# A change to a kernel

A Trainium2 kernel in raw Bass. Each change is traced through the code before it is run; then its result is given, and at the end why.

## The inputs

From the reference program:

~~~python
D_MODEL = 1024
BATCH = 1
SEQ = 256
DEPTH = 2
N_MIXERS = 4
Q_BLOCK = 128
GATHER_CHUNK = 16
MAX_POS_OFFSET = 4096
MLA_HEADS = 8
MLA_NOPE = 128
MLA_ROPE = 64
MLA_V = 128
MLA_Q_RANK = 256
MLA_KV_RANK = 256
ROPE_BASE = 10000.0
MOBA_HEADS = 8
MOBA_HD = 128
MOBA_BLOCK = 256
MOBA_TOPK = 3
NSA_HEADS = 8
NSA_GROUPS = 2
NSA_HD = 128
NSA_CMP_LEN = 32
NSA_CMP_STRIDE = 16
NSA_SEL_BLOCK = 64
NSA_SEL_TOPN = 16
NSA_WINDOW = 512
NSA_FORCE_BONUS = 100.0
SB_HEADS = 8
SB_HD = 128
D_FF = 2816
CONV_W = 3
LN_EPS = 1e-5
RMS_EPS = 1e-6
NEG = -1e30
TINY = 1e-30
DEEPNORM_ALPHA = (2 * DEPTH) ** 0.25
DEEPNORM_BETA = (8 * DEPTH) ** -0.25
HEAD_DIM = 64
A_Q_HEADS = 8
A_KV_HEADS = 2
A_GROUP = A_Q_HEADS // A_KV_HEADS
WINDOW = 128
BLOCK = 128
B_HEADS = 8
A_WIDTH = A_Q_HEADS * HEAD_DIM
A_KV_WIDTH = A_KV_HEADS * HEAD_DIM
B_WIDTH = B_HEADS * HEAD_DIM
ATTN_WIDTH = A_WIDTH + B_WIDTH
ATTN_IN = sum(ATTN_SPLITS)
REL_BUCKETS = 32
REL_MAX_EXACT = 16
REL_MAX_DIST = 128
LRU_BLOCKS = 8
def setup_inputs(seed=0):
    out = dict(first_inputs(seed))
    for name, value in second_inputs(seed + 1).items():
        if name != "x":
            out[name + "_2"] = value
    return out
def setup_inputs(seed=0):
    import zlib
    import numpy as np
    out = dict(_drawn_inputs(seed))
    spreads = {}
    factors = {'ffn_conv_b': 8.0,
     'mla_q_norm': 8.0,
     'mla_kv_norm': 8.0,
     'rel_bias_2': 8.0,
     'norm_g_2': 7.186,
     'ada_b_2': 3.603,
     'attn_sinks_2': 64.0,
     'attn_b_f_2': 4.105,
     'lru_conv_b_2': 6.17,
     'lru_w_a_2': 3.219,
     'lru_b_a_2': 64.0,
     'lru_b_x_2': 33.728}
    for name, (base, spread) in spreads.items():
        noise = np.random.default_rng([zlib.crc32(name.encode()), seed]).standard_normal(out[name].shape)
        drawn = base * np.exp(spread * noise) if base else spread * noise
        out[name] = __import__('jax').numpy.asarray(drawn.astype(out[name].dtype))
    for name, factor in factors.items():
        out[name] = (out[name] * factor).astype(out[name].dtype)
    return out
~~~

## The kernel

This version passes the check below. Parts that the changes do not touch are left out, as marked.

~~~python
from contextlib import ExitStack
import numpy as np
import concourse.bass as bass
from concourse import mybir
P = 128
D = 1024
KT = D // P
S = 256
QB = S // P
DFF = 2816
FT = DFF // P
FI = FT // 2
HEADS = 8
NOPE, ROPE, VD = 128, 64, 128
MLA_RANK = 256
# ... lines 16 to 21 left out
CAUSAL = P + S
# ... lines 23 to 29 left out
ACT = mybir.ActivationFunctionType
AX = mybir.AxisListType
F32 = mybir.dt.float32
F32R = mybir.dt.float32r
I32 = mybir.dt.int32
RAW = 3
UNITS = 6
# ... lines 37 to 43 stand in the diff
VZ = 10
C_ID, C_SWAP32, C_SWAP64, C_DUP, C_DUPS = (i * P for i in range(5))
C_MASK = 5 * P
C_COL = C_MASK + CAUSAL
C_SELF, C_SEL1 = C_COL + 6, C_COL + 14
C_BUCKET = C_COL + 22
C_END = C_BUCKET + 2 * S
PB = [
    [("c", 8), ("c_2", 8), ("q_norm", 2), ("kv_norm", 2), ("norm_g", 16), ("final_g", 8), ("conv2_w", 32),
     ("conv2_b", 8), ("b_a", 8), ("b_x", 8), ("lam", 8)],
# ... lines 54 to 89 left out
def weight_stream(w):
    out = []
    def cols(key, src, n0, n=256, copies=1):
        out.append((key, [(src[:, n0:n0 + n].rearrange("(k p) c -> p k c", p=P), i * n) for i in range(copies)],
                    n * copies))
    def rows2(name, src):
        for m in range(4):
            out.append(((name, m), [(src[m * 256:(m + 1) * 256, :].rearrange("(k p) c -> p k c", p=P), 0)], D))
    def ffn(i):
        for it in range(FI + 1):
            if it < FI:
                cols(("ffa", i, it), w["ffn_w_in"][i], it * 256)
                cols(("ffb", i, it), w["ffn_w_in"][i], DFF + it * 256)
            if it:
                src = w["ffn_w_out"][i][(it - 1) * 256:it * 256, :]
                out.append((("ffo", i, it - 1), [(src.rearrange("(k p) c -> p k c", p=P), 0)], 1024))
    mla_in = w["mla_w_in"][0]
    cols(("mla_in", 0), mla_in, 0)
    cols(("mla_in", 1), mla_in, 256)
    cols(("mla_in", 2), mla_in, 512, 64)
    for j in range(2):
        for name, width in (("uq", 768), ("ukv", 1024)):
            src = w[f"mla_w_{name}"][0][:, j * width:(j + 1) * width]
            if name == "uq":
                src = src.rearrange("(k p) (h c) -> p k h c", p=P, h=4)
                out.append(((name, j), [(src[:, k:k + 1, :, a:b], at) for k in range(2)
                                        for a, b, at in ((0, NOPE, 0), (NOPE, NOPE + ROPE, 4 * NOPE))], width))
            else:
                out.append(((name, j), [(src.rearrange("(k p) c -> p k c", p=P), 0)], width))
    rows2("mla_o", w["mla_w_o"][0])
    ffn(0)
    for part in range(3):
        for m in range(4):
            cols(("moba_in", part * 4 + m), w["moba_w_in"][0], part * 1024 + m * 256)
# ... lines 124 to 126 left out
    cols(("a_kv", 0), ain, 512)
    cols(("f", 0), ain, 2304, 8, 2)
    for m in range(2):
        cols(("a_q", m), ain, m * 256)
    for m in range(2):
        cols(("b_q", m), ain, 768 + m * 256)
    for m in range(2):
        cols(("b_k", m), ain, 1280 + m * 256)
    for m in range(2):
        cols(("b_v", m), ain, 1792 + m * 256)
    for m in range(4):
        cols(("a_gate", m), ain, 2312 + m * 256)
    rows2("attn_o", w["attn_w_out_2"][0])
# ... lines 140 to 151 stand in the diff
    mod, ada = w["mod_w"], w["ada_w_2"]
    out = []
    def rows(g, parts):
        for k in range(KT):
            out.append((g, k, [(src[k * P:(k + 1) * P, a:b], at) for src, a, b, at in parts]))
    groups = [
        [(mod[0], 0, 2048, 0)], [(mod[0], 2048, 4096, 0)], [(mod[0], 4096, 5120, 0)], [(mod[0], 5120, 6144, 0)],
# ... lines 159 to 164 left out
    for g in range(len(groups)):
        rows(g, groups[g])
    return out
def build(nc, w, consts, out):
    chunks = weight_stream(w)
    chunk_of = {key: n for n, (key, _, _) in enumerate(chunks)}
    row_tiles = [2 if key[0] in ("uq", "ukv", "ffo", "mla_o", "moba_o", "attn_o", "lru_o") else KT
                 for key, _, _ in chunks]
    length = [k * width for k, (_, _, width) in zip(row_tiles, chunks)]
    mods = modulation_stream(w)
    NG = 1 + max(g for g, _, _ in mods)
    NU = 2 * len(chunks)
    def unit0(*key):
# ... lines 178 to 184 stand in the diff
    mod_landed, count = [], [0] * MODRAW
    for n, (_, _, parts) in enumerate(mods):
        if n in early:
            mod_landed.append(16)
        else:
            count[mod_slot[n]] += 16 * len(parts)
            mod_landed.append(count[mod_slot[n]])
    with ExitStack() as ctx:
# ... lines 193 to 195 left out
        def sem(name):
            if name not in sems:
                sems[name] = ctx.enter_context(nc.semaphore(name))
            return sems[name]
        raw = sb("raw", [P, RAW, 2 * UL])
# ... lines 201 to 203 left out
        h_hi = sb("h_hi", [P, KT * S], F32R)
        h_lo = sb("h_lo", [P, KT * S], F32R)
        o_hi = sb("o_hi", [P, KT * S], F32R)
        o_lo = sb("o_lo", [P, KT * S], F32R)
# ... lines 208 to 210 left out
        qz = sb("qz", [P, KT * S])
        kk = sb("kk", [P, 12 * S])
        vv = sb("vv", [P, 2 * 12 * P])
        of = sb("of", [P, KT * S])
        bias = sb("bias", [P, 8 * S])
        prob = sb("prob", [P, SD * CAUSAL])
        probT = sb("probT", [P, 2 * CAUSAL])
        cst = sb("cst", [P, C_BUCKET])
        cols = sb("cols", [P, 5 * P])
        modc = sb("modc", [P, NG * 16])
        lncol = sb("lncol", [P, 12 * KT])
# ... lines 222 to 231 left out
        bank = [ctx.enter_context(nc.psum_tensor(f"bank{i}", [P, 512], F32)) for i in range(8)]
        def tiles(t, a, b):
            return t[:, a * S:b * S]
# ... lines 235 to 242 left out
        def vtile(t, n, a=0, b=P):
            return vv[:, (t * 12 + n) * P + a:(t * 12 + n) * P + b]
        prow = kk[:, 0:5 * P]
        cos, sin, pos, angle = (tiles(bias, i, i + 1) for i in (0, 1, 6, 7))
        dist = bias[:, 2 * S:2 * S + CAUSAL]
        turns = bias[:, 4 * S:5 * S]
        pos_i = vv[:, 2048:2048 + S].bitcast(I32)
        alibi = [vv[:, (t * 12 + 8) * P:(t * 12 + 8) * P + CAUSAL] for t in range(2)]
# ... lines 251 to 257 left out
        modacc = [of[:, :] if g in (3, 5, 7) else kk[:, 8 * S:12 * S] if g == 2 else
                  vv[:, 8 * S:12 * S] if g == 10 else modsum[:, :] for g in range(NG)]
        mod_width = [max(sum(src.shape[1] for src, _ in parts) for h, _, parts in mods if h == g) for g in range(NG)]
        mod_end = [1 + max(n for n, (h, _, _) in enumerate(mods) if h == g) for g in range(NG)]
# ... lines 262 to 265 left out
        def qrows(t, h):
            return qz[:, t * D + 512 * h:t * D + 512 * h + 512]
        gain_row = [bias[:, 4 * S:8 * S], bias[:, 4 * S:8 * S], vv[:, 0:D], vv[:, 0:D]]
        offset_row = [vv[:, 0:D], kk[:, 8 * S:12 * S], vv[:, D:2 * D], vv[:, D:2 * D]]
        final_row = kk[:, 8 * S:12 * S]
        last_unit = [unit0("mla_o", 3) + 1, unit0("ffo", 0, FI - 1) + 1, unit0("moba_o", 3) + 1,
                     unit0("ffo", 1, FI - 1) + 1, unit0("attn_o", 3) + 1, unit0("lru_o", 3) + 1]
# ... lines 273 to 276 left out
        turn_index = {n: i for i, n in enumerate(sorted((0, 1, 2, 4, 5)))}
# ... lines 278 to 288 left out
        pcol = {}
        for b, rows in enumerate(PB):
            at = b * P
            for name, n in rows:
                pcol[name] = cols[:, at:at + n]
                at += n
        c_act = small[:, 0:16]
        lam8 = small[:, 16:24]
# ... lines 297 to 306 left out
        def raw_unit(u):
            n = u // 2
            half_len = length[n] // 2
            return raw[:, n % RAW, (u % 2) * half_len:(u % 2 + 1) * half_len]
        HEAD = {"mla": 0, "moba": 8, "swa": 16, "fgt": 24}
        SCALE = {"mla": (NOPE + ROPE) ** -0.5, "moba": 128 ** -0.5, "swa": HD2 ** -0.5, "fgt": HD2 ** -0.5}
        turn_keys = [("moba_in", i) for i in range(12)]
        turn_keys += [("a_kv", 0), ("f", 0)] + [(n, m) for n in ("a_q", "b_q", "b_k", "b_v") for m in range(2)]
# ... lines 315 to 320 stand in the diff
        @block.sync
        def _(sp):
            for i, name in enumerate(("c", "c_2")):
                sp.dma_start(prow[8 * i:8 * i + 8, 0:P],
                             w[name].rearrange("a (n q) -> (a n) q", q=P)).then_inc(sem("c_in"), 16)
            sp.dma_start(cst[:, C_ID:C_ID + P], consts[:, C_ID:C_ID + P]).then_inc(sem("ident_in"), 16)
            sp.dma_start(pos_i, w["positions"].broadcast_to([P, S])).then_inc(sem("pos_in"), 16)
            sp.dma_start(posq_i[:, :], w["positions"][0].rearrange("(t p) -> p t", p=P), allow_slow_non_contiguous=True).then_inc(sem("pos_in"), 16)
            sp.dma_start(cst[:, P:C_BUCKET], consts[:, P:C_BUCKET]).then_inc(sem("const_in"), 16)
            sp.dma_start(prob[0:BUCKETS + 1, 0:2 * S],
                         consts[0:BUCKETS + 1, C_BUCKET:C_END]).then_inc(sem("buckets_in"), 16)
            for n in early:
                sp.dma_start(early_slot(n), mods[n][2][0][0]).then_inc(sem(f"mod_early{n}"), 16)
            sp.dma_start(x[:, :].rearrange("p (t f) -> p t f", t=2),
                         w["x"][0].rearrange("(t p) f -> p t f", p=P)).then_inc(sem("x_in"), 16)
            sp.dma_start(sinks[:, :], w["attn_sinks_2"].broadcast_to([P, 8])).then_inc(sem("attn_in"), 16)
            for i in range(2):
                sp.dma_start(bf[8 * i:8 * i + 8, :], w["attn_b_f_2"].rearrange("a b -> b a"), allow_slow_non_contiguous=True).then_inc(
                    sem("attn_in"), 16)
            for n, (key, parts, width) in enumerate(chunks):
                if n < RAW:
                    sp.wait_ge(sem("mod_summed"), early[n] + 1)
                else:
                    sp.wait_ge(sem("w_lo_ready"), 2 * (n - RAW) + 2)
                dst = raw[:, n % RAW, 0:length[n]].rearrange("p (k c) -> p k c", c=width)
                rows = row_tiles[n] // 2
                for i, (src, at) in enumerate(parts):
# ... lines 348 to 353 stand in the diff
                                         src[:, j * rows:(j + 1) * rows]).then_inc(sem(f"w_in{n % RAW}_{j}"), 16)
            for t in range(2):
                for h in range(2):
                    sp.wait_ge(sem("out_rows"), 2 * t + h + 1)
                    sp.dma_start(out[0, t * P:(t + 1) * P, 512 * h:512 * h + 512], qrows(t, h)).then_inc(
                        sem("stored"), 16)
            sp.wait_ge(sem("stored"), 64)
        N_PARAM = sum(len(rows) for rows in PB) - 2
        @block.gpsimd
        def _(pool):
# ... lines 364 to 375 left out
            modulation(early[-1] + 1, KT)
# ... lines 377 to 379 left out
            modulation(KT, 4 * KT)
# ... lines 381 to 388 left out
            modulation(4 * KT, 7 * KT - 1)
            for h in range(2, HEADS):
                alibi_table(h)
                if h in (4, 7):
                    n = 7 * KT - 1 + (h - 4) // 3
                    modulation(n, n + 1)
            modulation(7 * KT + 1, 8 * KT)
# ... lines 396 to 399 left out
            pool.wait_ge(sem("q_rotated"), 2)
            for a in range(0, P, SKEW):
                src = bass.AP(ebias.tensor, P - 1 - a, [[CAUSAL - 1, SKEW], [SKEW * CAUSAL, 8], [1, S]])
                pool.dma_start(grid(bias[a:a + SKEW, :], 8), src).then_inc(sem("bias_in"), 16)
            modulation(8 * KT, 8 * KT + VZ)
            pool.wait_ge(sem("x_updated"), 4)
# ... lines 406 to 413 stand in the diff
        def _(pe):
            fold_n = [0]
            def start_unit(u):
                pe.wait_ge(sem("w_hi_ready"), u + 1)
                pe.wait_ge(sem("w_lo_ready"), u + 1)
            def feature_product(dst, u, cut, a_hi, a_lo, first, last):
                pe.matmul(dst, cut(hi(u)), a_hi, start=first, stop=False, skip_group_check=True)
                pe.matmul(dst, cut(hi(u)), a_lo, start=False, stop=False, skip_group_check=True)
                return pe.matmul(dst, cut(lo(u)), a_hi, start=False, stop=last, skip_group_check=True)
# ... lines 423 to 426 left out
            def columns_chunk(key, dst, a, width=256, e=None, heads=None):
                u0 = unit0(*key)
                step = min(width, P)
                for u in (u0, u0 + 1):
                    start_unit(u)
                    for k in range(4):
                        kt = 4 * (u - u0) + k
                        if e is not None:
                            pe.wait_ge(sem("h_ready"), 8 * e + kt + 1)
                        if heads is not None:
                            pe.wait_ge(sem("o_ready"), heads[kt])
                        for f in range(width // step):
                            at = k * width + f * step
                            ins = feature_product(dst[0:step, f * S:(f + 1) * S], u,
                                                  lambda r: r[:, at:at + step], tiles(a[0], kt, kt + 1),
                                                  tiles(a[1], kt, kt + 1), kt == 0 and f == 0, kt == KT - 1)
                    if u == u0:
                        ins.then_inc(sem("w_used"), 1)
                return ins
            def end_chunk(ins):
                ins.then_inc(sem("w_used"), 1)
            def turn(key):
                n = turn_of[key]
                if n >= 4:
                    pe.wait_ge(sem("turn_read"), n - 3)
                return bank[n % 4]
            def fold(g, b, parts=range(4)):
                pe.wait_ge(sem("mod_summed"), mod_end[g])
                for part in parts[:mod_width[g] // (4 * P)]:
# ... lines 456 to 458 left out
                    if part in row_parts.get(g, ()):
# ... lines 460 to 467 left out
            def norm_turns(n):
                src = x if norm_src[n] == "x" else qz
                i = turn_index[n]
                for t in range(2):
                    for m in range(KT):
# ... lines 473 to 483 left out
            def attention(kind, scores, value, pair):
                h0 = HEAD[kind]
                for t in range(HEADS + 3):
                    if t < HEADS:
# ... lines 488 to 492 left out
                        for i, (q, k) in enumerate(ops):
# ... lines 494 to 533 left out
            def out_projection(name, g=None, parts=range(4)):
                u0 = unit0(name, 0)
# ... lines 536 to 555 left out
            def ffn(l):
                for i in range(FI + 1):
# ... lines 558 to 572 left out
                    if i:
                        u0 = unit0("ffo", l, i - 1)
# ... lines 575 to 584 left out
                        else:
# ... lines 586 to 592 left out
                            row_block(unit0("ffo", l, FI - 2) + 1, (o_hi, o_lo), held, 1, 1, False, False).then_inc(sem("w_used"), 1)
                            row_block(u0, (o_hi, o_lo), slot(u0), 1, 1, False, False).then_inc(sem("w_used"), 1)
                            row_block(u0 + 1, (o_hi, o_lo), slot(u0 + 1), 1, 1, False, True).then_inc(sem("w_used"), 1)
# ... lines 596 to 640 left out
            for j in range(2):
                u0 = unit0("uq", j)
# ... lines 643 to 668 left out
                u0 = unit0("ukv", j)
# ... lines 670 to 690 left out
            attention("mla",
                      lambda h: [(tiles(qz, h, h + 1), tiles(kk, h, h + 1)),
                                 (tiles(of, h // 2, h // 2 + 1), tiles(of, 6 + h % 2, 7 + h % 2))],
# ... lines 694 to 700 left out
            for i in range(8):
                end_chunk(columns_chunk(("moba_in", i), turn(("moba_in", i)), (h_hi, h_lo), e=None if i else 2))
                if i >= 6:
                    fold(5, (5, 6), (0, 1) if i == 6 else (2, 3))
            def token_chunk(key):
                b = turn(key)
                u0 = unit0(*key)
                for u in (u0, u0 + 1):
                    start_unit(u)
                    for k in range(4):
                        kt = 4 * (u - u0) + k
                        for t in range(2):
                            at = kt * S + t * P
                            ins = token_product(b[:, t * S:(t + 1) * S], u, lambda r: r[:, k * 256:(k + 1) * 256],
                                                h_hi[:, at:at + P], h_lo[:, at:at + P], kt == 0 and t == 0,
                                                kt == KT - 1)
                    if u == u0:
                        ins.then_inc(sem("w_used"), 1)
                end_chunk(ins)
            for i in range(8, 12):
                token_chunk(("moba_in", i))
            pe.wait_ge(sem("turn_read"), 12)
            attention("moba", lambda h: [(tiles(qz, h, h + 1), tiles(kk, h, h + 1))],
# ... lines 724 to 729 left out
            key = ("a_kv", 0)
            end_chunk(columns_chunk(key, turn(key), (h_hi, h_lo), e=4))
            key = ("f", 0)
            end_chunk(columns_chunk(key, turn(key), (h_hi, h_lo), 16))
            fold(8, (5, 6))
            for name in ("a_q", "b_q"):
                for m in range(2):
                    end_chunk(columns_chunk((name, m), turn((name, m)), (h_hi, h_lo)))
            pe.wait_ge(sem("turn_read"), turn_of[("a_kv", 0)] + 1)
# ... lines 739 to 743 left out
            for m in range(2):
                end_chunk(columns_chunk(("b_k", m), turn(("b_k", m)), (h_hi, h_lo)))
            for m in range(2):
                token_chunk(("b_v", m))
            pe.wait_ge(sem("turn_read"), turn_of[("b_v", 1)] + 1)
            pe.wait_ge(sem("akv_spread"), 8)
            attention("swa",
                      lambda h: [(tiles(qz, h // 2, h // 2 + 1), tiles(kk, h // 4 * 2 + h % 2, h // 4 * 2 + h % 2 + 1))],
# ... lines 752 to 756 left out
            attention("fgt",
                      lambda h: [(tiles(qz, 4 + h // 2, 5 + h // 2), tiles(kk, 4 + h, 5 + h)),
                                 (rstd[:, S:2 * S], tiles(bias, h, h + 1))],
                      lambda h, t: vtile(t, 4 + h), True)
            pe.wait_ge(sem("shifted"), 32)
            for m in range(4):
                key = ("a_gate", m)
                end_chunk(columns_chunk(key, turn(key), (h_hi, h_lo)))
            pe.wait_ge(sem("turn_read"), turn_of[("a_gate", 1)] + 1)
            fold(9, (2, 3))
            out_projection("attn_o")
            norm_turns(5)
# ... lines 769 to 795 stand in the diff
            nxt = [0]
            def ahead(u):
                while nxt[0] <= min(u, NU - 1):
                    v = nxt[0]
                    act.wait_ge(sem(f"w_in{v // 2 % RAW}_{v % 2}"), landed[v // 2])
                    if v >= UNITS:
                        act.wait_ge(sem("w_used"), v - UNITS + 1)
                    act.activation(hi(v), raw_unit(v), ACT.Copy).then_inc(sem("w_hi_ready"), 1)
                    nxt[0] += 1
            def product(*key):
                u = unit0(*key) + 1
                ahead(u + AHEAD)
                act.wait_ge(sem("w_used"), u + 1)
            def h_high(e, m, src):
                act.activation(tiles(h_hi, m, m + 1), tiles(src, m, m + 1), ACT.Identity,
                               bias=lncol[:, 16 * e + 8 + m:16 * e + 9 + m],
                               scale=lncol[:, 16 * e + m:16 * e + m + 1]).then_inc(sem("h_hi_ready"), 1)
# ... lines 813 to 821 left out
            def squares(n, t, h, centre=False):
                if centre:
                    ins = act.activation(qrows(t, h), xrows(t, h), ACT.Square, bias=nst(t, N_PIVOT),
# ... lines 825 to 834 left out
            def root(n, t):
                act.wait_ge(stage("squared", n), 4 * order(n) + 2 * t + 2)
                act.wait_ge(stage("offset_ready", n), 2 * order(n) + t + 1)
                act.activation(nst(t, N_STD), nst(t, N_SQ + 1), ACT.Sqrt, bias=nst(t, N_OFF), scale=1.0 / D).then_inc(
                    stage("rooted", n), 1)
            def normed(n, t, h):
                act.wait_ge(stage("recip_ready", n), 2 * order(n) + t + 1)
                if norm_src[n] == "x":
                    ins = act.activation(xrows(t, h), xrows(t, h), ACT.Identity, bias=nst(t, N_NB), scale=nst(t, N_R))
                else:
                    ins = act.activation(qrows(t, h), xrows(t, h), ACT.Copy, scale=nst(t, N_R))
                ins.then_inc(sem("xn_act"), 1)
            def evict(n):
                e, i = norm_h[n], turn_index[n]
                def high(m):
                    act.wait_ge(sem("h_evicted"), 8 * i + m + 1)
                    act.activation(tiles(h_hi, m, m + 1), tiles(hf, m, m + 1), ACT.Copy).then_inc(
                        sem("h_hi_act"), 1)
                act.wait_ge(sem("coefs"), e + 1)
                for m in range(KT):
                    if m % 2 == 0:
                        act.wait_ge(sem("xn_turned"), 4 * i + m // 2 + 1)
                    act.activation(tiles(hf, m, m + 1), h_slot(m), ACT.Identity,
                                   bias=lncol[:, 16 * e + 8 + m:16 * e + 9 + m],
                                   scale=lncol[:, 16 * e + m:16 * e + m + 1]).then_inc(sem("h_evicted"), 1)
                    if m and m % 2 == 0:
                        high(m - 1)
                high(KT - 1)
# ... lines 863 to 907 left out
            def attention(kind, pair, first_unit):
# ... lines 909 to 911 left out
                for t in range(HEADS + 3):
                    if t < HEADS:
# ... lines 914 to 921 left out
                        if kind == "swa":
                            act.activation(st[:, 8:10], st[:, 2:4], ACT.Exp,
                                           bias=sinks[:, t:t + 1]).then_inc(sem("sink_ready"), 1)
                    if 1 <= t < HEADS + 1:
# ... lines 926 to 929 left out
                        act.activation(p[:, 0:P], p[:, 0:P], ACT.Copy, scale=st[:, 6:7]).then_inc(
                            sem("prob_part"), 1)
                        act.activation(p[:, P:CAUSAL], p[:, P:CAUSAL], ACT.Copy, scale=st[:, 7:8]).then_inc(
# ... lines 933 to 953 left out
            def ffn(l):
                w2, cb = pcol[f"conv_w{l}"], pcol[f"conv_b{l}"]
                for i in range(FI):
                    n = l * FI + i
                    product("ffa", l, i)
                    for t in range(2):
                        f = 2 * i + t
                        s = 2 * (n % 2) + t
                        act.activation(tiles(conv, s, s + 1), bank[0][:, t * S:(t + 1) * S], ACT.Identity,
                                       bias=cb[:, f:f + 1], scale=w2[:, 2 * FT + f:2 * FT + f + 1]).then_inc(
# ... lines 964 to 979 left out
            act.activation(c_act, bank[3][:, 0:16], ACT.Silu).then_inc(sem("c_act"), 1)
# ... lines 981 to 1006 left out
            for m in range(4):
                act.wait_ge(sem("x_turned"), 2 * m + 2)
                act.activation(tiles(qz, 2 * m, 2 * m + 2), bank[4 + m][:, :], ACT.Copy).then_inc(sem("x_copied"), 1)
            act.wait_ge(sem("bias_turned"), 1)
            act.activation(probT[0:8, 0:2 * S], bank[3][0:8, :], ACT.Copy, scale=1 / SCALE["swa"]).then_inc(
# ... lines 1012 to 1020 left out
            for j in range(2):
# ... lines 1022 to 1026 left out
                act.activation(tiles(rstd, j, j + 1), bank[3][:, j * S:(j + 1) * S], ACT.Sqrt, bias=RMS_EPS,
                               scale=1.0 / MLA_RANK).then_inc(sem("c_rooted"), 1)
# ... lines 1029 to 1034 left out
            act.activation(sin, sin, ACT.Sin, scale=const(C_COL + 1)).then_inc(sem("rotary"), 1)
            for j in range(2):
                product("uq", j)
                act.activation(tiles(qz, 4 * j, 4 * j + 2), bank[5][:, :], ACT.Copy).then_inc(sem("uq_copied"), 1)
                act.activation(tiles(qz, 4 * j + 2, 4 * j + 4), bank[6][:, :], ACT.Copy).then_inc(sem("uq_copied"), 1)
                if j:
                    act.wait_ge(sem("q_rotated"), 1)
                act.activation(tiles(of, 4, 6), bank[7][:, :], ACT.Copy).then_inc(sem("uq_copied"), 1)
# ... lines 1043 to 1048 left out
                for t in range(2):
                    at = (t * 12 + 4 * j) * P
                    act.activation(vv[:, at:at + 4 * P], bank[2 + 2 * t][:, :], ACT.Copy).then_inc(
# ... lines 1052 to 1061 left out
            def turned(key):
                product(*key)
                return bank[turn_of[key] % 4]
            for i in range(8):
                b = turned(("moba_in", i))
                dst = qz if i < 4 else kk
                act.activation(tiles(dst, 2 * (i % 4), 2 * (i % 4) + 2), b[:, :], ACT.Copy).then_inc(
                    sem("turn_read"), 1)
# ... lines 1070 to 1073 left out
            for i in range(4):
                b = turned(("moba_in", 8 + i))
                dst = vv[:, :].rearrange("p (t f) -> p t f", t=2)[:, :, 2 * i * P:(2 * i + 2) * P]
                act.activation(dst, grid(b[:, :], 2), ACT.Copy).then_inc(sem("turn_read"), 1)
            attention("moba", False, unit0("moba_o", 0))
            ln_rows(2)
            sqrt_table()
            ahead(last_unit[2] + TAIL)
# ... lines 1082 to 1086 left out
            b = turned(("a_kv", 0))
            act.activation(tiles(kk, 8, 10), b[:, :], ACT.Copy).then_inc(sem("turn_read"), 1)
            b = turned(("f", 0))
            act.wait_ge(sem("attn_in"), 16 * 3)
            act.activation(prob[0:16, 0:S], b[0:16, 0:S], ACT.Identity, bias=bf[:, :]).then_inc(sem("turn_read"), 1)
            for i, name in enumerate(("a_q", "b_q")):
                for m in range(2):
                    b = turned((name, m))
                    at = 4 * i + 2 * m
                    act.activation(tiles(qz, at, at + 2), b[:, :], ACT.Copy).then_inc(sem("turn_read"), 1)
            act.wait_ge(sem("f_abs"), 1)
            act.activation(prob[0:16, 2 * S:3 * S], prob[0:16, S:2 * S], ACT.Exp, scale=-1.0).then_inc(
# ... lines 1099 to 1101 left out
            for m in range(2):
                b = turned(("b_k", m))
                dst = grid(kk[:, (4 + 4 * m) * S:(8 + 4 * m) * S], 2)
                act.activation(dst[:, :, 0:S], grid(b[:, :], 2), ACT.Copy, scale=half[0]).then_inc(
                    sem("bk_low"), 1)
                act.activation(dst[:, :, S:2 * S], grid(b[:, :], 2), ACT.Copy, scale=half[1]).then_inc(
                    sem("turn_read"), 1)
            act.wait_ge(sem("vv_zero"), 1)
            for m in range(2):
                b = turned(("b_v", m))
                for o in range(2):
                    src = b[:, :].rearrange("p (t i o f) -> p t i o f", t=2, i=2, o=2)[:, :, :, o, :]
                    dst = vv[:, :].rearrange("p (t i o f) -> p t i o f", t=2, i=6, o=2)
                    dst = dst[:, :, 2 + 2 * m:4 + 2 * m, o, o * 64:(o + 1) * 64]
                    for t in range(2):
                        last = act.activation(dst[:, t], src[:, t], ACT.Copy)
                        last.then_inc(sem("turn_read" if o and t else "bv_part"), 1)
            attention("swa", True, unit0("a_gate", 0))
            act.wait_ge(sem("lam_abs"), 1)
            act.activation(small[:, 48:56], small[:, 40:48], ACT.Exp, scale=-1.0).then_inc(
                sem("lam_exp"), 1)
            attention("fgt", True, unit0("a_gate", 0))
            for m in range(4):
                b = turned(("a_gate", m))
                if m >= 2:
                    act.wait_ge(sem("head_gated"), m - 1)
                act.activation(prob[:, (m % 2) * 512:(m % 2 + 1) * 512], b[:, :], ACT.Silu).then_inc(
                    sem("turn_read"), 1)
                act.wait_ge(sem("head_gated"), m + 1)
                act.activation(tiles(o_hi, 2 * m, 2 * m + 2), tiles(of, 2 * m, 2 * m + 2), ACT.Copy).then_inc(
                    sem("o_hi_ready"), 1)
            sqrt_table()
            ahead(last_unit[4] + TAIL)
            rms_norm(5, 4)
            gate_bias(5)
            for m in range(4):
                b = turned(("xr", m))
                for t in range(2):
                    f = 2 * m + t
                    act.activation(tiles(kk, f, f + 1), b[:, t * S:(t + 1) * S], ACT.Identity,
                                   bias=pcol["conv2_b"][:, f:f + 1],
                                   scale=pcol["conv2_w"][:, 24 + f:25 + f]).then_inc(sem("xc_started"), 1)
                if m == 1:
                    act.wait_ge(sem("h_ready"), 48)
                    act.dma_start(final_row, w["final_g_2"].rearrange("(o f) -> o f", o=1).broadcast_to(
                        [P, D])).then_inc(sem("final_in"), 16)
# ... lines 1148 to 1185 stand in the diff
        @block.vector
        def _(dve):
            nxt, mod_n, fold_n, chain = [0], [0], [0], [0]
            def link(ins):
                chain[0] += 1
                ins.then_inc(sem("vec_step"), 1)
                dve.wait_ge(sem("vec_step"), chain[0])
            def magnitude(dst, src):
                return dve.scalar_tensor_tensor(dst, src, -1.0, src, ALU.mult, ALU.max)
            def ahead(u):
                while nxt[0] <= min(u, NU - 1):
                    v = nxt[0]
                    dve.wait_ge(sem("w_hi_ready"), v + 1)
                    dve.tensor_tensor(lo(v), raw_unit(v), hi(v).bitcast(F32), ALU.subtract).then_inc(
                        sem("w_lo_ready"), 1)
                    nxt[0] += 1
            def product(*key):
                u = unit0(*key) + 1
                ahead(u + AHEAD)
                dve.wait_ge(sem("w_used"), u + 1)
# ... lines 1206 to 1209 left out
            def modulate(count):
                for n in range(mod_n[0], mod_n[0] + count):
                    g, k, _ = mods[n]
# ... lines 1213 to 1226 left out
                mod_n[0] += count
            def fold(g, b, parts=range(4)):
                width = mod_width[g] // (4 * P)
                rows = row_parts.get(g, ())
                for part in parts[:width]:
# ... lines 1232 to 1234 left out
                    if part in rows:
# ... lines 1236 to 1243 left out
                own = [part for part in range(width) if part not in rows]
                if not own or own[-1] not in parts:
# ... lines 1246 to 1249 left out
                link(dve.tensor_tensor(modc[:, at:at + n], modc[:, at:at + n], pcol[name][:, r:r + n], ALU.add))
            def mod8(g, half):
                return modc[:, 16 * g + 8 * half:16 * g + 8 * half + 8]
            def coefficients(e, shift, scale, gain=None, offset=None):
                cs, ct = lncol[:, 16 * e:16 * e + 8], lncol[:, 16 * e + 8:16 * e + 16]
                link(dve.tensor_scalar(cs, scale, 1.0, None, ALU.add))
# ... lines 1256 to 1267 left out
            def h_low(e, m):
                dve.wait_ge(sem("h_full"), 8 * e + m + 1)
                dve.wait_ge(sem("h_hi_ready"), 8 * e + m + 1)
                dve.tensor_tensor(tiles(h_lo, m, m + 1), tiles(hf, m, m + 1),
                                  tiles(h_hi, m, m + 1).bitcast(F32), ALU.subtract).then_inc(sem("h_ready"), 1)
            def out_projection(name, after=lambda i: None):
                u0 = unit0(name, 0)
# ... lines 1275 to 1319 left out
            def low(n):
                i = turn_index[n]
                for m in range(KT):
# ... lines 1323 to 1329 left out
                    dve.tensor_tensor(tiles(h_lo, m, m + 1), tiles(hf, m, m + 1),
                                      tiles(h_hi, m, m + 1).bitcast(F32), ALU.subtract).then_inc(sem("h_ready"), 1)
# ... lines 1332 to 1555 left out
            dve.tensor_scalar(tiles(of, 7, 8), tiles(kk, 7, 8), half[1], None, ALU.mult).then_inc(
# ... lines 1557 to 1611 left out
            dve.wait_ge(sem("turn_read"), turn_of[("f", 0)] + 1)
            v = prob[0:16, 0:S]
            magnitude(prob[0:16, S:2 * S], v).then_inc(sem("f_abs"), 1)
# ... lines 1615 to 1633 left out
            product("b_k", 0)
            modulate(1)
            dve.wait_ge(sem("f_exp"), 1)
            q, r = prob[0:16, 3 * S:4 * S], of[0:16, 0:S]
            log1p(q, prob[0:16, 2 * S:3 * S], (prob[0:16, S:2 * S], r))
            product("b_k", 1)
# ... lines 1640 to 1645 left out
            for m in range(2):
                product("b_v", m)
            dve.wait_ge(sem("bias_in"), 16 * (P // SKEW))
            dve.wait_ge(sem("attn_in"), 16 * 3)
            attention("swa", True, unit0("a_gate", 0), (),
                      lambda t: (tiles(bias, t, t + 1)[:, P:S], tiles(bias, t, t + 1)))
            for h in range(HEADS):
                dve.tensor_scalar(tiles(bias, h, h + 1), rstd[:, 0:S], const(C_SELF + h), const(C_SEL1 + h),
                                  ALU.mult, ALU.add).then_inc(sem("decay_ready"), 1)
            lam, lab, lex = pcol["lam"], small[:, 40:48], small[:, 48:56]
            magnitude(lab, lam).then_inc(sem("lam_abs"), 1)
            attention("fgt", True, unit0("a_gate", 0), (2, 5), causal)
# ... lines 1658 to 1661 left out
            link(dve.tensor_scalar(lam8, small[:, 80:88], -LRU_C, None, ALU.mult))
            def o_low(src, m, count):
                dve.wait_ge(sem("o_hi_ready"), count + m + 1)
                dve.tensor_tensor(tiles(o_lo, 2 * m, 2 * m + 2), tiles(src, 2 * m, 2 * m + 2),
                                  tiles(o_hi, 2 * m, 2 * m + 2).bitcast(F32), ALU.subtract).then_inc(
                                      sem("o_ready"), 1)
            for m in range(5):
                if m < 4:
                    product("a_gate", m)
                    dve.wait_ge(sem("turn_read"), turn_of[("a_gate", m)] + 1)
                    dve.wait_ge(sem("pair_read"), 8)
                    dve.tensor_tensor(tiles(of, 2 * m, 2 * m + 2), tiles(of, 2 * m, 2 * m + 2),
                                      prob[:, (m % 2) * 512:(m % 2 + 1) * 512], ALU.mult).then_inc(
                                          sem("head_gated"), 1)
                if m:
                    o_low(of, m - 1, 16)
# ... lines 1678 to 1680 left out
            coefficients(5, mod8(9, 0), mod8(9, 1), pcol["norm_g"][:, 8:16])
# ... lines 1682 to 1688 left out
            cw = pcol["conv2_w"]
            def xc_low(m):
                dve.wait_ge(sem("xc_hi"), m + 1)
                dve.tensor_tensor(tiles(o_lo, 2 * m, 2 * m + 2), tiles(kk, 2 * m, 2 * m + 2),
                                  tiles(o_hi, 2 * m, 2 * m + 2).bitcast(F32), ALU.subtract).then_inc(
                                      sem("xc_ready"), 1)
            for m in range(4):
                product("xr", m)
                b = bank[turn_of[("xr", m)] % 4]
# ... lines 1698 to 1706 left out
                        if j:
                            link(ins)
                        else:
                            ins.then_inc(sem("xc_full"), 1)
                dve.nop().then_inc(sem("turn_read"), 1)
                if m:
# ... lines 1713 to 1753 stand in the diff
            for t in range(2):
                for h in range(2):
                    dve.scalar_tensor_tensor(qrows(t, h), xrows(t, h), nst(t, N_R), final_row[:, 512 * h:512 * h + 512],
                                             ALU.mult, ALU.mult).then_inc(sem("out_rows"), 1)
INPUTS = ["x", "c", "positions", "mod_w", "mod_b", "ln_g", "ln_b", "ffn_w_in", "ffn_conv_w", "ffn_conv_b",
          "ffn_w_out", "mla_w_in", "mla_q_norm", "mla_w_uq", "mla_kv_norm", "mla_w_ukv", "mla_w_o", "moba_w_in",
# ... lines 1760 to 1778 left out
~~~

## The check

Each version is built for the chip and then run in the instruction-level simulator with its race detector on. The run must end, and the outputs must be finite and agree with the reference within bounds. A version can fail by a data race, a semaphore race, a deadlock, NaN or inf, wrong values, a read of memory that it has not written, or a refusal by the build. The simulator fills memory that was never written with NaN and refuses most reads of bytes that still belong to an earlier tile.

## Change 1, to the kernel above

~~~diff
--- before.py
+++ after.py
@@ -37,7 +37,6 @@
 UL = 1024
 AHEAD = UNITS - 1
 MODRAW = 2
-LRU_EARLY = 1
 SD = 3
 SKEW = 8
 TAIL = 3
@@ -140,12 +139,11 @@
     lin = w["lru_w_in_2"][0]
     for m in range(4):
         cols(("xr", m), lin, m * 256)
-    for m in range(LRU_EARLY):
-        cols(("l_gate", m), lin, 1024 + m * 256)
-    for name in ("a", "x"):
-        out.append(((f"w_{name}", 0), [(w[f"lru_w_{name}_2"][0].rearrange("n w v -> w n v"), 0)], 128))
-    for m in range(LRU_EARLY, 4):
-        cols(("l_gate", m), lin, 1024 + m * 256)
+    a_and_x = [w[f"lru_w_{name}_2"][0].rearrange("n w v -> w n v") for name in ("a", "x")]
+    for i in range(2):
+        out.append((("wax", i), [(src[:, 4 * i:4 * i + 4], 0) for src in a_and_x], 128))
+        for m in ((0,), (1, 2, 3))[i]:
+            cols(("l_gate", m), lin, 1024 + m * 256)
     rows2("lru_o", w["lru_w_out_2"][0])
     return out
 def modulation_stream(w):
@@ -178,7 +176,7 @@
         return 2 * chunk_of[key]
     landed, count = [], [0] * RAW
     for n, (key, parts, _) in enumerate(chunks):
-        count[n % RAW] += 16 * (2 if key[0] == "uq" else len(parts))
+        count[n % RAW] += 16 * {"uq": 2, "wax": 1}.get(key[0], len(parts))
         landed.append(count[n % RAW])
     early = range(MODRAW, MODRAW + RAW + 1)
     mod_slot = [n % MODRAW for n in range(len(mods))]
@@ -315,6 +313,8 @@
         turn_keys += [("a_gate", m) for m in range(4)] + [("xr", m) for m in range(4)]
         turn_keys += [("l_gate", m) for m in range(4)]
         turn_of = {key: n for n, key in enumerate(turn_keys)}
+        gate_banks = [[(4, 5), (6, 7)], [(1, 2), (3, 4)]]
+        l_gate_banks = [0, 5, 6, 2]
         def early_slot(n):
             return raw[:, n - MODRAW, :] if n < MODRAW + RAW else vv[:, 0:2048]
         block = ctx.enter_context(nc.Block())
@@ -348,6 +348,8 @@
                     if key[0] == "uq":
                         to = dst[:, i // 2, at:at + 4 * src.shape[3]].rearrange("p (h c) -> p h c", h=4)
                         sp.dma_start(to, src[:, 0]).then_inc(sem(f"w_in{n % RAW}_{i // 2}"), 16)
+                    elif key[0] == "wax":
+                        sp.dma_start(dst[:, i * rows:(i + 1) * rows, :], src).then_inc(sem(f"w_in{n % RAW}_{i}"), 16)
                     else:
                         for j in range(2):
                             sp.dma_start(dst[:, j * rows:(j + 1) * rows, at:at + src.shape[2]],
@@ -406,8 +408,8 @@
             pool.memset(vv[:, :], 0.0).then_inc(sem("vv_zero"), 1)
             modulation(8 * KT + VZ, len(mods))
             for i in range(2):
-                pool.wait_ge(sem("rg_read"), 8 + 4 * i + 4)
-                pool.wait_ge(sem("xc_ready"), 4)
+                pool.wait_ge(sem("rg_read"), 8 * i + 8)
+                pool.wait_ge(sem("xc_ready"), 2 * i + 2)
                 pool.tensor_tensor(tiles(vv, 4 * i, 4 * i + 4), tiles(vv, 4 * i, 4 * i + 4),
                                    tiles(kk, 4 * i, 4 * i + 4), ALU.mult).then_inc(sem("ix_ready"), 1)
         @block.tensor
@@ -769,27 +771,30 @@
             for m in range(4):
                 key = ("xr", m)
                 end_chunk(columns_chunk(key, turn(key), (h_hi, h_lo), e=None if m else 5))
-            for m in range(LRU_EARLY):
-                key = ("l_gate", m)
-                end_chunk(columns_chunk(key, turn(key), (h_hi, h_lo)))
-            pe.wait_ge(sem("turn_read"), turn_of[("l_gate", LRU_EARLY - 1)] + 1)
-            for i, name in enumerate(("w_a", "w_x")):
-                u0 = unit0(name, 0)
-                for u in (u0, u0 + 1):
+            def gates(i):
+                for j in range(2):
+                    u = unit0("wax", i) + j
                     start_unit(u)
                     for k in range(4):
-                        n = 4 * (u - u0) + k
-                        if i == 0:
+                        n = 4 * i + k
+                        if j == 0 and k % 2 == 0:
                             pe.wait_ge(sem("xc_ready"), n // 2 + 1)
-                        ins = feature_product(bank[4 * i + n // 2][:, (n % 2) * S:(n % 2 + 1) * S], u,
+                        ins = feature_product(bank[gate_banks[i][j][k // 2]][:, (k % 2) * S:(k % 2 + 1) * S], u,
                                               lambda r: r[:, k * P:(k + 1) * P], tiles(o_hi, n, n + 1),
                                               tiles(o_lo, n, n + 1), True, True)
                     ins.then_inc(sem("w_used"), 1)
+            gates(0)
+            pe.wait_ge(sem("turn_read"), turn_of[("xr", 0)] + 1)
+            end_chunk(columns_chunk(("l_gate", 0), bank[l_gate_banks[0]], (h_hi, h_lo)))
+            pe.wait_ge(sem("turn_read"), turn_of[("xr", 3)] + 1)
+            pe.wait_ge(sem("rg_read"), 2)
+            gates(1)
             pe.wait_ge(sem("rg_read"), 8)
-            for m in range(LRU_EARLY, 4):
-                key = ("l_gate", m)
-                end_chunk(columns_chunk(key, turn(key), (h_hi, h_lo)))
+            end_chunk(columns_chunk(("l_gate", 1), bank[l_gate_banks[1]], (h_hi, h_lo)))
+            end_chunk(columns_chunk(("l_gate", 2), bank[l_gate_banks[2]], (h_hi, h_lo)))
             pe.wait_ge(sem("rg_read"), 16)
+            end_chunk(columns_chunk(("l_gate", 3), bank[l_gate_banks[3]], (h_hi, h_lo)))
+            pe.wait_ge(sem("turn_read"), turn_of[("l_gate", 2)] + 1)
             out_projection("lru_o", 10)
         @block.scalar
         def _(act):
@@ -1148,38 +1153,45 @@
                 act.wait_ge(sem("xc_full"), 2 * m + 2)
                 act.activation(tiles(o_hi, 2 * m, 2 * m + 2), tiles(kk, 2 * m, 2 * m + 2), ACT.Copy).then_inc(
                     sem("xc_hi"), 1)
-            for m in range(LRU_EARLY):
-                b = turned(("l_gate", m))
-                act.activation(prob[:, m * 512:(m + 1) * 512], b[:, :], ACT.Silu).then_inc(sem("turn_read"), 1)
-            for i, (name, dst, pb) in enumerate((("w_a", qz, "b_a"), ("w_x", vv, "b_x"))):
-                product(name, 0)
-                for n in range(KT):
-                    act.activation(tiles(dst, n, n + 1), bank[4 * i + n // 2][:, (n % 2) * S:(n % 2 + 1) * S],
-                                   ACT.Sigmoid, bias=pcol[pb][:, n:n + 1]).then_inc(sem("rg_read"), 1)
-            ahead(unit0("l_gate", LRU_EARLY) + AHEAD)
+            def decay(i):
+                a, b = 4 * i, 4 * i + 4
+                act.wait_ge(sem("rate_ready"), 4 * i + 4)
+                act.activation(tiles(bias, a, b), tiles(qz, a, b), ACT.Tanh).then_inc(sem("rate_tanh"), 1)
+                act.wait_ge(sem("rate_tanh"), i + 1)
+                act.activation(tiles(of, a, b), tiles(qz, a, b), ACT.Exp, scale=2.0).then_inc(sem("decay_exp"), 1)
+                act.wait_ge(sem("decay_exp"), 2 * i + 1)
+                act.activation(tiles(qz, a, b), tiles(qz, a, b), ACT.Exp).then_inc(sem("decay_exp"), 1)
             for i in range(2):
-                act.wait_ge(sem("rate_ready"), 4 * i + 4)
-                act.activation(tiles(bias, 4 * i, 4 * i + 4), tiles(qz, 4 * i, 4 * i + 4), ACT.Tanh).then_inc(
-                    sem("rate_tanh"), 1)
-                act.wait_ge(sem("rate_tanh"), i + 1)
-                act.activation(tiles(of, 4 * i, 4 * i + 4), tiles(qz, 4 * i, 4 * i + 4), ACT.Exp,
-                               scale=2.0).then_inc(sem("decay_exp"), 1)
-                act.wait_ge(sem("decay_exp"), 2 * i + 1)
-                act.activation(tiles(qz, 4 * i, 4 * i + 4), tiles(qz, 4 * i, 4 * i + 4), ACT.Exp).then_inc(
-                    sem("decay_exp"), 1)
-            ahead(unit0("l_gate", LRU_EARLY) + 1 + AHEAD)
+                product("wax", i)
+                for j, (dst, pb) in enumerate(((qz, "b_a"), (vv, "b_x"))):
+                    for k in range(4):
+                        n = 4 * i + k
+                        act.activation(tiles(dst, n, n + 1),
+                                       bank[gate_banks[i][j][k // 2]][:, (k % 2) * S:(k % 2 + 1) * S], ACT.Sigmoid,
+                                       bias=pcol[pb][:, n:n + 1]).then_inc(sem("rg_read"), 1)
+                ahead(unit0("l_gate", i) + AHEAD)
+                decay(i)
+                ahead(unit0("l_gate", i) + 1 + AHEAD)
             for i in range(2):
                 act.wait_ge(sem("ratio_ready"), i + 1)
                 act.activation(tiles(of, 4 * i, 4 * i + 4), tiles(of, 4 * i, 4 * i + 4), ACT.Sqrt,
                                scale=-1.0).then_inc(sem("input_root"), 1)
-            for m in range(LRU_EARLY, 4):
-                b = turned(("l_gate", m))
-                act.wait_ge(sem("ix_ready"), 2)
-                act.activation(tiles(kk, 2 * m, 2 * m + 2), b[:, :], ACT.Silu).then_inc(sem("turn_read"), 1)
-            for m in range(4):
+            def gate_out(m):
+                product("l_gate", m)
+                act.wait_ge(sem("ix_ready"), m // 2 + 1)
+                act.activation(tiles(kk, 2 * m, 2 * m + 2), bank[l_gate_banks[m]][:, :], ACT.Silu).then_inc(
+                    sem("turn_read"), 1)
+            def gated_high(m):
                 act.wait_ge(sem("l_gated"), m + 1)
                 act.activation(tiles(o_hi, 2 * m, 2 * m + 2), tiles(kk, 2 * m, 2 * m + 2), ACT.Copy).then_inc(
                     sem("o_hi_ready"), 1)
+            gate_out(0)
+            gate_out(1)
+            gate_out(2)
+            gated_high(0)
+            gate_out(3)
+            for m in range(1, 4):
+                gated_high(m)
             sqrt_table()
             ahead(last_unit[5] + TAIL)
             rms_norm(6, 5)
@@ -1713,41 +1725,38 @@
                     xc_low(m - 1)
                 modulate(1)
             xc_low(3)
-            product("l_gate", LRU_EARLY - 1)
-            product("w_a", 0)
-            for n in range(KT):
-                dve.wait_ge(sem("rg_read"), n + 1)
-                dve.tensor_scalar(tiles(qz, n, n + 1), tiles(qz, n, n + 1), lam8[:, n:n + 1], None,
-                                  ALU.mult).then_inc(sem("rate_ready"), 1)
-            product("w_x", 0)
-            ahead(unit0("l_gate", LRU_EARLY) + AHEAD)
             for i in range(2):
                 a, b = 4 * i, 4 * i + 4
+                ahead(unit0("wax", i) + 1 + AHEAD)
+                for k in range(4):
+                    n = 4 * i + k
+                    dve.wait_ge(sem("rg_read"), 8 * i + k + 1)
+                    dve.tensor_scalar(tiles(qz, n, n + 1), tiles(qz, n, n + 1), lam8[:, n:n + 1], None,
+                                      ALU.mult).then_inc(sem("rate_ready"), 1)
+                ahead(unit0("l_gate", i) + AHEAD)
                 dve.wait_ge(sem("decay_exp"), 2 * i + 2)
                 dve.scalar_tensor_tensor(tiles(of, a, b), tiles(of, a, b), 1.0, tiles(bias, a, b), ALU.add,
                                          ALU.mult).then_inc(sem("ratio_ready"), 1)
-            ahead(unit0("l_gate", LRU_EARLY) + 1 + AHEAD)
-            for i in range(2):
-                a, b = 4 * i, 4 * i + 4
-                dve.wait_ge(sem("input_root"), i + 1)
-                dve.wait_ge(sem("ix_ready"), i + 1)
-                link(dve.tensor_tensor(tiles(vv, a, b), tiles(vv, a, b), tiles(of, a, b), ALU.mult))
-                for m in range(4 * i, 4 * i + 4):
-                    dve.tensor_tensor_scan(tiles(bias, m, m + 1), tiles(qz, m, m + 1), tiles(vv, m, m + 1), 0.0,
+                ahead(unit0("l_gate", i) + 1 + AHEAD)
+            ahead(unit0("l_gate", 2) + AHEAD)
+            for m in range(4):
+                if m % 2 == 0:
+                    a, b = 2 * m, 2 * m + 4
+                    dve.wait_ge(sem("input_root"), m // 2 + 1)
+                    dve.wait_ge(sem("ix_ready"), m // 2 + 1)
+                    link(dve.tensor_tensor(tiles(vv, a, b), tiles(vv, a, b), tiles(of, a, b), ALU.mult))
+                for n in (2 * m, 2 * m + 1):
+                    dve.tensor_tensor_scan(tiles(bias, n, n + 1), tiles(qz, n, n + 1), tiles(vv, n, n + 1), 0.0,
                                            ALU.mult, ALU.add).then_inc(sem("scanned"), 1)
-            for m in range(LRU_EARLY, 4):
-                product("l_gate", m)
-            for m in range(5):
-                if m == 4:
-                    o_low(kk, 3, 20)
-                    continue
+                if m in (1, 2):
+                    ahead(unit0("l_gate", 2) + m + AHEAD)
                 dve.wait_ge(sem("turn_read"), turn_of[("l_gate", m)] + 1)
                 dve.wait_ge(sem("scanned"), 2 * m + 2)
-                dve.tensor_tensor(tiles(kk, 2 * m, 2 * m + 2),
-                                  tiles(kk, 2 * m, 2 * m + 2) if m >= LRU_EARLY else prob[:, m * 512:(m + 1) * 512],
+                dve.tensor_tensor(tiles(kk, 2 * m, 2 * m + 2), tiles(kk, 2 * m, 2 * m + 2),
                                   tiles(bias, 2 * m, 2 * m + 2), ALU.mult).then_inc(sem("l_gated"), 1)
                 if m:
                     o_low(kk, m - 1, 20)
+            o_low(kk, 3, 20)
             out_projection("lru_o", lambda i: fold(10, (0, 1)) if i == 2 else None)
             rms_norm(6, 5)
             dve.wait_ge(sem("final_in"), 16)
~~~

### Trace

1. Hunks in order.
 - `LRU_EARLY` goes.
 - The stream becomes xr0-3, wax0, l_gate0, wax1, l_gate1-3, lru_o. Each wax chunk has two parts of [128, 4, 128].
 - `landed` counts 16 per wax chunk.
 - `gate_banks` and `l_gate_banks` are new.
 - SP sends wax part i to `w_in{slot}_{i}`.
 - Pool waits change to `rg_read` 8/16 and `xc_ready` 2/4.
 - PE gets `gates(i)`, and the l_gates move to banks 0, 5, 6, 2.
 - ACT gets `decay`, `gate_out` and `gated_high`, and `prob` is no longer used for l_gate0.
 - DVE interleaves rate, ratio, scan and gating.

2. DMA layout. Row tiles are KT = 8 and width is 128, so length is 1024 and `rows` = 4. Part a fills raw columns 0:512 and part x fills 512:1024. `raw_unit` halves are 512 wide, so unit `unit0("wax", i)` holds a and the next holds x, which is how `gates` uses j. Each `w_in` semaphore gets one 16 per chunk, and `{"wax": 1}` counts exactly that. One transfer per semaphore per chunk keeps the full count meaningful.

3. Turn numbers. moba is 0-11, a_kv 12, f 13, a_q/b_q 14-17, b_k/b_v 18-21, a_gate 22-25, xr 26-29, l_gate 30-33. The xr banks are therefore 2, 3, 0, 1.

4. `gates(0)` writes banks 4-7. xr0 ran with `e=5`, so PE has already waited for `h_ready` 48, and every evicted norm tile precedes that. Nothing printed later reads banks 4-7 before the sigmoids. Each 256-column product is a closed group, so `first_mm` on the second half of a bank clears bits but not the first half's data.

5. l_gate0 goes to bank 0, last used by xr2, but the wait is `turn_of[("xr", 0)] + 1` = 27, while xr2's release is 29. Is bank 0 overwritten under its readers? PE issued `gates(0)` first, and its k = 2 product waited for `xc_ready` 2. That increment comes from `xc_low(1)`, which DVE executes at m = 2, after xr2's bank reads and its `nop`. The Trainium skill describes the VectorE queue as strict FIFO, so the later subtraction completes behind those reads. ACT's two xr2 reads start `kk` (`xc_started`), onto which DVE adds its taps; the exact wait is left out, but the turn_read nop, which also frees the bank from ACT, comes before `xc_low(1)`. The weak wait is redundant because `pe.wait_ge(sem("xc_ready"), n // 2 + 1)` is stronger.

6. `gates(1)` writes a to banks 1, 2 and x to banks 3, 4. `turn_read` 30 covers xr0 and xr1, so banks 2 and 3 are free; bank 1, last read for xr3, is closed by `xc_ready` 3, which the first product of `gates(1)` waits for. Bank 4 held a tiles 0 and 1, and `rg_read` 2 is exactly their two sigmoids. l_gate1 in bank 5 (rg 3, 4) and l_gate2 in bank 6 (rg 5, 6) sit behind `rg_read` 8. l_gate3 in bank 2 (rg 11, 12) sits behind 16.

7. Before lru_o, PE waits for `turn_read` 33, which frees banks 0, 5 and 6; `rg_read` 16 frees 1, 3, 4 and 7. Only bank 2 still waits for ACT. The output banks of `out_projection` are left out. Its fold names banks 0 and 1, both free by then.

8. Unit rotation, with B = first xr unit: wax0 is B+8,9; l0 B+10,11; wax1 B+12,13; l1 B+14,15; l2 B+16,17; l3 B+18,19; lru_o from B+20. ACT needs `w_used` v-5 for unit v.
 - After xr3 both ACT and DVE have reached B+12.
 - ACT `product("wax", 0)` goes to B+14 and needs count B+9, the a unit of `gates(0)`. Its lo is ready and it needs only `xc_ready` 2.
 - ACT goes to B+15 before `decay(0)`. DVE goes to B+14, makes the rates, goes to B+15, then waits for `decay_exp` 2. No cycle.
 - ACT B+16 needs count B+11, the first half of l0. PE can reach that.
 - ACT `product("wax", 1)` goes to B+18 and needs B+13, the a unit of `gates(1)`, which waits only for `rg_read` 2 and old turns.
 - ACT B+19, `decay(1)`, then B+20 needs B+15: l_gate1's first half, behind `rg_read` 8, already given.

9. Tail. DVE `ahead` to B+21 needs ACT's hi there. ACT gets it in `gate_out(2)`, which goes to B+22. Before it, ACT needs `ratio_ready` 2 (DVE gave it before its B+20 step) and `ix_ready` 1 (Pool, with no DVE wait beyond xc). At m = 1 DVE goes to B+22, then `o_low(kk, 0, 20)` needs `o_hi_ready` 21, supplied by `gated_high(0)` placed before `gate_out(3)`. At m = 2 DVE needs B+23, and `gate_out(3)` goes to B+24 with count B+19, l_gate3's first half. At m = 3 it waits for `turn_read` 34. The cycle stays open.

10. SP refill: chunk n waits for lo of chunk n-3. ACT's B+20 is xr0's chunk + 10 and needs lo of units B+14 and B+15, done by DVE before `decay_exp` is awaited. B+24 needs lo of B+18 and B+19, done at DVE's B+19 step.

11. Data hazards. `gate_out(0)` and `gate_out(1)` overwrite `kk` tiles 0-3 after `ix_ready` 1, when Pool has read them, and Pool waited for `xc_ready` 2. `gate_out(2)` and `gate_out(3)` wait for 2. Pool's `vv` tiles are complete at `rg_read` 8 (5-8) and 16 (13-16). `gated_high(0)` overwrites `o_hi` after `product("l_gate", 2)`, that is `w_used` B+18, so both gate products are done; `o_low` follows through `o_hi_ready`.

12. DVE dropped several `w_used` waits. `lo(v)` is written after `w_hi_ready` v+1, which ACT gives only after `w_used` v-5, so slot reuse remains ordered.

13. Arithmetic: rates use `lam8[:, n]`, biases use column n, and `decay(i)` runs on the same four tiles. The semaphore steps 2i+1 and 2i+2 are issued by ACT alone. All eight scans keep initial value 0.0, and the gate multiplies matching tiles, so values stay equal.

14. Weighing: no deadlock, stale bank or wrong index was found. The riskiest access is l_gate0 in bank 0 behind a wait naming xr0, closed by `xc_ready` 2 in `gates(0)`. Residual doubt lies in that indirect ordering and in the unseen `out_projection` lines. The forecast is a pass.

Verdict before the run: it passes the check (chance of passing: 82 in 100).

### Result

The version passed the check. It also gave the right result on a Trainium2 chip.

## Why change 1 passed

A near version deadlocked:

~~~text
DeadlockException: Deadlock detected!
simulate(): machine quiescent with 7 timeline(s) still parked — deadlock:
  Core 0: ACT waits for PE, PE waits for ACT.
  Core 0: ACT is stuck at I-8761 (Activation, kernel.py:808): w_used (Sem149) is 238 and must be >= 239. PE I-6932 (Matmult, kernel.py:428) would add 1, but comes 13 instructions after I-6919, where PE is stuck; 7 more instructions would add to it.
  Core 0: PE is stuck at I-6919 (EventSemaphore, just before kernel.py:426): turn_read (Sem174) is 32 and must be >= 33. ACT I-8764 (Activation, kernel.py:1182) would add 1, but comes 2 instructions after I-8761, where ACT is stuck; 1 more instruction would add to it.
[cut]
~~~

From that version to this one:

~~~diff
--- before.py
+++ after.py
@@ -786,13 +786,13 @@
             gates(0)
             pe.wait_ge(sem("turn_read"), turn_of[("xr", 0)] + 1)
-            columns_chunk(("l_gate", 0), bank[l_gate_banks[0]], (h_hi, h_lo))
+            end_chunk(columns_chunk(("l_gate", 0), bank[l_gate_banks[0]], (h_hi, h_lo)))
             pe.wait_ge(sem("turn_read"), turn_of[("xr", 3)] + 1)
             pe.wait_ge(sem("rg_read"), 2)
             gates(1)
             pe.wait_ge(sem("rg_read"), 8)
-            columns_chunk(("l_gate", 1), bank[l_gate_banks[1]], (h_hi, h_lo))
-            columns_chunk(("l_gate", 2), bank[l_gate_banks[2]], (h_hi, h_lo))
+            end_chunk(columns_chunk(("l_gate", 1), bank[l_gate_banks[1]], (h_hi, h_lo)))
+            end_chunk(columns_chunk(("l_gate", 2), bank[l_gate_banks[2]], (h_hi, h_lo)))
             pe.wait_ge(sem("rg_read"), 16)
-            columns_chunk(("l_gate", 3), bank[l_gate_banks[3]], (h_hi, h_lo))
+            end_chunk(columns_chunk(("l_gate", 3), bank[l_gate_banks[3]], (h_hi, h_lo)))
             pe.wait_ge(sem("turn_read"), turn_of[("l_gate", 2)] + 1)
             out_projection("lru_o", 10)
~~~

The weak place is the count of `w_used` around the four `l_gate` chunks. `columns_chunk` increments it once, after the first half (`if u == u0`); the second increment exists only in `end_chunk`, which this version puts round all four calls.

The first `xr` unit is 222: the wait for 239 belongs to unit 244, which is B+22 in the trace's terms. So PE has finished 20 units, 222 to 241, when it reaches the wait before `out_projection("lru_o", 10)`. With every increment present the count is 242.

The near version omitted `end_chunk` four times, which leaves 242 - 4 = 238, the value in the message. ACT was in `gate_out(2)`: `product("l_gate", 2)` calls `ahead` to 239 + 5 = 244, and `act.wait_ge(sem("w_used"), v - UNITS + 1)` asks for 239. PE sat at `turn_of[("l_gate", 2)] + 1` = 33 with `turn_read` at 32, and only the activation behind ACT's wait gives 33. The message names both ends, I-8761 and I-6919.

The deciding rule comes from the code: one `w_used` increment per finished unit. Given that, ACT's 239 is met at `l_gate2`'s first half (unit 238), and the 240 that `product` then asks for at its second half, both before PE's wait for 33. The passing run and the chip run agree.

The trace in hindsight. The forecast was right. Steps 8 and 9 decided it by counting two increments per chunk, though they never quote `end_chunk`, the line that supplies the second. The near version's 238 against 239 confirms their unit arithmetic.

Step 8 has one false statement: the a unit of `gates(1)` "waits only for `rg_read` 2 and old turns". It also waits for `xc_ready` 3 and 4 and, through `start_unit`, for the hi and lo of its unit. Both `xc_ready` values come from DVE before its rate loop, so the conclusion stands.

Step 4 (norm banks), step 5 (ACT's reads of bank 0) and step 7 (`out_projection` banks) rest on left-out lines. The passing run settles those doubts for the simulator.

To carry over. When matmul chunks are reordered or moved off a helper such as `turn`, count the slot-release increments of every call, both halves, and compare the total with the producer's look-ahead wait just before PE next waits for that producer.
